# A change to a kernel

A Trainium2 kernel in raw Bass. Each change is traced through the code before it is run; then its result is given, and at the end why.

## The inputs

From the reference program:

~~~python
D_MODEL = 2048
BATCH = 1
SEQ = 256
DEPTH = 1
GRID_W = 64
D_ATTN = D_MODEL // 2
HEAD_DIM = 128
N_ATTN_HEADS = D_ATTN // HEAD_DIM
WIN_R = 8
WIN_C = 16
D_REC = D_MODEL - D_ATTN
REC_BLOCKS = 8
REC_BLOCK_W = D_REC // REC_BLOCKS
CONV_W = 4
C_RG = 8.0
D_IN_PROJ = 3 * D_ATTN + 2 * D_REC
D_FF = -(-8 * D_MODEL // (3 * 256)) * 256
D_PLE = 256
EPS = 1e-6
NEG_INF = -1e9
GLA_HEADS = 4
GLA_DK = 64
GLA_DV = 128
GLA_GATE_RANK = 16
GLA_TAU = 16.0
GLA_CHUNK = 64
DIL_HEADS = 12
DIL_PATTERNS = ((128, 1), (512, 4), (2048, 16))
ROPE_THETA = 500000.0
ROPE_DIM = HEAD_DIM // 4
MASK_VALUE = -1e30
PEER_HEADS = 8
PEER_NKEYS = 128
PEER_NEXPERTS = PEER_NKEYS * PEER_NKEYS
PEER_QDIM = 256
PEER_TOPK = 16
PEER_TOKEN_BLOCK = 128
GLA_QK_W = GLA_HEADS * GLA_DK
GLA_V_W = GLA_HEADS * GLA_DV
DIL_W = DIL_HEADS * HEAD_DIM
MIX_W = GLA_V_W + DIL_W
IN_SPLITS = (GLA_QK_W, GLA_QK_W, GLA_V_W, GLA_GATE_RANK, GLA_GATE_RANK, GLA_V_W, DIL_W, DIL_W, DIL_W)
IN_W = sum(IN_SPLITS)
def setup_inputs(seed=0):
    out = dict(first_inputs(seed))
    for name, value in second_inputs(seed + 1).items():
        if name != "x":
            out[name + "_2"] = value
    return out
def setup_inputs(seed=0):
    import zlib
    import numpy as np
    out = dict(_drawn_inputs(seed))
    spreads = {}
    factors = {'rpb': 4.123,
     'b_rg_a': 8.0,
     'b_rg_i': 8.0,
     'g_attn_out': 3.862,
     'g_rec_out': 3.746,
     'g_mix_post': 2.938,
     'g_ffn_pre': 3.043,
     'g_ffn_post': 3.99,
     'g_ple_pre': 7.586,
     'g_ple_post': 4.067,
     'norm1_g_2': 5.567,
     'gla_up_f_2': 3.262,
     'gla_bias_f_2': 6.991,
     'gla_up_b_2': 3.577,
     'gla_bias_b_2': 7.076,
     'gla_out_g_2': 25.692,
     'q_norm_g_2': 8.0,
     'k_norm_g_2': 8.0,
     'norm2_g_2': 33.68}
    for name, (base, spread) in spreads.items():
        noise = np.random.default_rng([zlib.crc32(name.encode()), seed]).standard_normal(out[name].shape)
        drawn = base * np.exp(spread * noise) if base else spread * noise
        out[name] = jnp.asarray(drawn.astype(out[name].dtype))
    for name, factor in factors.items():
        out[name] = (out[name] * factor).astype(out[name].dtype)
    return out
~~~

## The kernel

This version passes the check below. Parts that the changes do not touch are left out, as marked.

~~~python
import numpy as np
import concourse.bass as bass
from concourse import mybir
from contextlib import ExitStack
F32 = mybir.dt.float32
F32R = mybir.dt.float32r
U32 = mybir.dt.uint32
BF16 = mybir.dt.bfloat16
ALU = mybir.AluOpType
ACT = mybir.ActivationFunctionType
AX = mybir.AxisListType
P = 128
T = 256
# ... lines 14 to 19 left out
NCH = 512
HD = 128
SCALE = HD ** -0.5
HEADS1 = 8
HEADS2 = 12
# ... lines 25 to 27 left out
PIECE = 1024
STAGES = [("in1", 80), ("out1", 32), ("ffn", 176), ("down", 88), ("gate", 32), ("in2", 96),
          ("out2", 32), ("query", 32), ("peer_down", 256), ("peer_up", 256)]
ROUND0, _n = {}, 0
for _name, _pieces in STAGES:
    ROUND0[_name] = _n // 4
# ... lines 34 to 36 left out
def after(name, pieces):
    return 4 * ROUND0[name] + pieces
# ... lines 39 to 51 left out
def shape_constants():
# ... lines 53 to 69 left out
    col = np.arange(64)
# ... lines 71 to 75 left out
    times = (gap <= 64).astype(np.float32) + (gap % 4 == 0) + (gap % 16 == 0)
    times = times.reshape(TT, P, T).transpose(1, 0, 2).astype(np.float32)
    dil = np.stack([np.where(times == 0, -1e30, 0.0), times], 1).astype(np.float32)
    return c, band, dil
def build(nc, stream, cols, cons, band, dil, x, rpb, w_gates, gains, p_t, w_proj, w_gd, up_fb,
          qk_gain, sub_keys, spill, out):
    ctx = ExitStack()
    with ctx:
# ... lines 84 to 87 left out
        def place(name, shape, at, dt=F32):
            return nc.alloc_sbuf_tensor_at(name, shape, dt, offset=base + at)
# ... lines 90 to 102 left out
        W_AT = RING_AT + 40960
        assert base + W_AT + 131072 <= nc.sbuf_usable_end, (base, nc.sbuf_usable_end)
        xx = place("xx", [P, KB, 2, T], X_AT, F32R)
        xh, xl = xx[:, :, 0, :], xx[:, :, 1, :]
# ... lines 107 to 111 left out
        Z_AT = W_AT + 40960
# ... lines 113 to 115 left out
        def col(name, i, n=1):
            o, _ = COLS[name]
            return cols_sb[:, o + i:o + i + n]
# ... lines 119 to 121 left out
        ps = ctx.enter_context(nc.psum_tensor("ps", [P, 8, 512], F32))
        loaded = [sem(f"loaded{k}") for k in range(4)]
        hi_done, unit_used, half_used = sem("hi_done"), sem("unit_used"), sem("half_used")
        lo_done = [sem(f"lo_done{k}") for k in range(4)]
        free_d, free_a = sem("free_d"), sem("free_a")
        x_hi, x_lo = sem("x_hi"), sem("x_lo")
# ... lines 128 to 138 left out
        at_s, at_b, at_m, at_e, at_p, at_t, at_c, at_o, at_f = (sem(n) for n in (
# ... lines 140 to 149 left out
        g_pe, g_dve, g_act = sem("gla_pe"), sem("gla_dve"), sem("gla_act")
        qk_reduced, qk_ms, qk_rt, qk_ready, qk_turned, q_copied, k_copied = (
            sem(n) for n in ("qk_reduced", "qk_ms", "qk_rt", "qk_ready",
                             "qk_turned", "q_copied", "k_copied"))
        got_dil, got_keys = sem("got_dil"), sem("got_keys")
# ... lines 155 to 198 left out
        CSP = 104
# ... lines 200 to 206 left out
        qn, kn, vn = (place(n, [P, TT, HEADS2 * HD], Z_AT + 12288 * k)
                      for k, n in enumerate(("qn", "kn", "vn")))
        qk_n = (qn, kn)
        GZ = Z_AT + 36864
        qa_t = place("qa_t", [P, 2, T], GZ)
        ka_t = place("ka_t", [P, 2, T], GZ + 2048)
        va = place("va", [P, TT, GLA_W], GZ + 4096)
        sra = place("sra", [P, TT, GLA_W], GZ + 8192)
        g1, g2, g3, g4 = (place(f"g{k + 1}", [P, 4, T], GZ + 12288 + 4096 * k) for k in range(4))
        kst = place("kst", [P, TT, 4, P], GZ + 12288)
        sc_t = place("sc_t", [P, 4, 512], GZ + 28672)
        state = place("state", [P, 2, 3, 2, P], GZ + 36864)
        o_n = place("o_n", [P, TT, GLA_W], GZ + 43008)
        sqt = place("sqt", [P, TT, NCH], GZ + 47104)
        rope_t = place("rope_t", [P, 4, 12, 16], GZ + 47104)
        qkg = place("qkg", [P, 2, HD], GZ + 51200)
        wgd = place("wgd", [P, KB, 32], GZ + 28672)
        wgd_h = place("wgd_h", [P, KB, 32], GZ + 28672 + 2048, F32R)
        wgd_l = place("wgd_l", [P, KB, 32], GZ + 28672 + 4096, F32R)
        gd_t = place("gd_t", [32, T], GZ + 28672 + 6400)
        up = place("up", [32, 512], GZ + 28672 + 7424)
        q_t2 = place("q_t2", [P, HEADS2, T], W_AT + 16384)
# ... lines 229 to 234 stand in the diff
        sc_rest = place("sc_rest", [P, 32, NKEY], W2_AT + 24576)
        cand = place("cand", [P, 16, 256], W2_AT)
        cand_rest = place("cand_rest", [P, 16, 256], W2_AT + 24576)
        pick = place("pick", [P, 256, 16], W2_AT + 24576)
        R_AT = W2_AT + 40960
        top = place("top", [P, 32, 16], R_AT)
# ... lines 241 to 295 left out
        def tr_slot(s):
            return ps[:, 4 + s % 4, (s // 4) * T:(s // 4) * T + T]
        @block.sync
        def _(sp):
# ... lines 300 to 308 left out
            for b in range(8):
                sp.wait_ge(fin_done, b + 1)
                tt, c = out_part(b)
                sp.dma_start(out[tt * P:(tt + 1) * P, c * NCH:(c + 1) * NCH],
                             hx_end[:, tt, c * NCH:(c + 1) * NCH]).then_inc(out_stored, 16)
# ... lines 314 to 331 left out
        def _(act):
# ... lines 333 to 336 left out
            def take_hi(i, k, first=False):
                if isinstance(i, int) and (i, k) in ahead:
                    return
                act.wait_ge(loaded[k], i * 16 + 16)
                if not first:
                    act.wait_ge(unit_used, i * 4 + (k - 3))
                nc.scalar.activation(hi[:, k, :], raw[:, k, :], ACT.Copy).then_inc(hi_done, 1)
            def take_ahead(i, *ks):
                for k in ks:
                    take_hi(i, k)
                    ahead.add((i, k))
            def norm(n, gain, following=None):
# ... lines 349 to 365 left out
                for kb in range(KB):
                    act.wait_ge(tr_done, 16 * n + kb + 1)
                    nc.scalar.activation(xh[:, kb, :], tr_slot(kb % 8), ACT.Copy,
                                         scale=col(gain, kb)).then_inc(x_hi, 1)
# ... lines 370 to 372 left out
            nc.scalar.activation(st(LAMW, 16), st(LAMW, 16), ACT.Exp, scale=-1.0).then_inc(soft_e, 1)
# ... lines 374 to 379 left out
            def tanh_group(g, n):
                z, which = g // 2, g % 2
# ... lines 382 to 386 left out
                nc.scalar.activation(to, ps[:, 4 + n // 2, (n % 2) * T:(n % 2) * T + T], ACT.Tanh,
                                     scale=0.5, bias=st(BA2 + 16 * which + 8 * z + n))\
                    .then_inc(tanh_done, 1)
            def decay(z, n):
# ... lines 391 to 398 left out
                nc.scalar.activation(th_a[:, z, n, :], th_a[:, z, n, :], ACT.Exp,
                                     scale=st(CSP + 16 + c), bias=st(CSP + 16 + c))\
# ... lines 401 to 405 left out
            def gelu(b):
                act.wait_ge(unit_used, after("in1", 18 + 2 * b))
                nc.scalar.activation(yg[:, b, :], t_bank(b % 4), ACT.Gelu_apprx_tanh)\
                    .then_inc(free_a, 1)
# ... lines 410 to 412 left out
            def attend(n0, heads, slots, times):
                s_sb, p_sb_, pt = slots
                def exps(h):
                    n = n0 + h
                    act.wait_ge(at_m, n + 1)
                    for qt in range(TT):
                        if times is None:
# ... lines 420 to 428 left out
                def copy_turned(h):
                    n = n0 + h
                    act.wait_ge(at_t, n + 1)
                    if h >= 2:
                        act.wait_ge(at_o, n - 1)
# ... lines 434 to 443 stand in the diff
                nc.scalar.activation(mo_r[:, branch, :], mo_r[:, branch, :], ACT.Sqrt)\
                    .then_inc(mo_rt, 1)
            def mo_split(branch):
                act.wait_ge(mo_ready, 1 + branch)
                src, kb0 = ((xc, 8), (attn_t, 0))[branch]
                for n in range(8):
                    nc.scalar.activation(xh[:, kb0 + n, :], src[:, n, :], ACT.Copy,
                                         scale=col("g_mo", kb0 + n)).then_inc(x_hi, 1)
            exps, copy_turned = attend(0, HEADS1, at1, None)
# ... lines 453 to 467 left out
            for h in range(HEADS1 - 2):
                task(57 + 4 * h, exps, h)
                task(59 + 4 * h, copy_turned, h)
            for u in range(4, 80):
                take_hi(u // 4, u % 4)
# ... lines 473 to 481 left out
            act.wait_ge(unit_used, after("in1", 80))
# ... lines 483 to 486 left out
            act.wait_ge(x_lo, 32)
            act.dma_start(gbc[:], gains[0]).then_inc(got_gain, 16)
            def post_squares(name):
                per = 22 if name == "down" else 8
                a0 = {"out1": 8, "down": 56}[name]
                def squares(where):
                    pair = where % 2
                    act.wait_ge(unit_used, after(name, per * (where + 1)))
                    if where >= 2:
                        act.wait_ge(free_a, a0 + where - 1)
# ... lines 497 to 500 left out
                    ins.then_inc(free_a, 1)
# ... lines 502 to 518 left out
            def silu(f, s):
                act.wait_ge(gate_summed, f + 1)
                act.wait_ge(prod_done, f - 1) if not isinstance(f, int) or f >= 2 else None
                nc.scalar.activation(sil[:, s, :], t_bank(4 + 2 * s), ACT.Silu).then_inc(free_a, 1)
# ... lines 523 to 560 left out
            def sigmoids(c):
                act.wait_ge(unit_used, after("gate", 8 * c + 8))
# ... lines 563 to 568 left out
                ins.then_inc(free_a, 1)
# ... lines 570 to 599 left out
            def decays():
# ... lines 601 to 603 left out
                for d in range(2):
                    nc.scalar.activation(st(GDEC + 8 * d, 8).rearrange("p (m c) -> p m c", c=4),
                                         last_of(d), ACT.Exp, scale=1.0 / 16)
                nc.scalar.activation(g4[:], g4[:], ACT.Exp, scale=1.0 / 16).then_inc(g_act, 1)
            def silu_r():
                act.wait_ge(unit_used, after("in2", 24))
                for tt in range(TT):
                    ins = nc.scalar.activation(sra[:, tt, :], ps[:, 2 + tt, :], ACT.Silu)
                ins.then_inc(free_a, 1)
            def qk_squares(c):
                act.wait_ge(unit_used, after("in2", 32 + 8 * c))
# ... lines 615 to 621 left out
                ins.then_inc(free_a, 1)
            def qk_root(which):
                act.wait_ge(qk_ms, which + 1)
                nc.scalar.activation(st(SRT, 24), st(SRT, 24), ACT.Sqrt).then_inc(qk_rt, 1)
            def o_squares():
# ... lines 627 to 629 left out
            def o_root():
                act.wait_ge(g_dve, 10)
                nc.scalar.activation(st(GRT, 8), st(GRT, 8), ACT.Sqrt).then_inc(g_act, 1)
            def q_copy(h):
                act.wait_ge(qk_turned, h + 1)
                nc.scalar.activation(q_t2[:, h, :], tr_slot(h % 8), ACT.Copy).then_inc(q_copied, 1)
# ... lines 636 to 647 stand in the diff
            act.wait_ge(g_pe, 7)
# ... lines 649 to 670 stand in the diff
                    take_hi(i + ROUND0["query"], k)
            act.wait_ge(spilled, 16)
            def expert_gelu(j, bank):
                if isinstance(j, int) and j >= GATE0:
                    act.wait_ge(down_summed, j - GATE0 + 1)
                    n, v = gated_before(j), expert_sum(j)
                else:
                    act.wait_ge(unit_used, j * 2 + after("peer_down", 2))
# ... lines 679 to 685 left out
                ins.then_inc(free_a, 1)
            r0 = ROUND0["peer_down"]
            def gelu_rounds(j0, r, first=False):
                for half in range(2):
                    for k in range(2):
                        take_hi(r + half, k)
                    if not (first and half == 0):
                        expert_gelu(j0 + (2 * half - 1), (2 * half - 1) % 4)
                    for k in range(2, 4):
                        take_hi(r + half, k)
                    expert_gelu(j0 + 2 * half, 2 * half)
            gelu_rounds(0, r0, True)
            with act.Fori(1, 7) as i:
# ... lines 699 to 708 left out
            act.wait_ge(unit_used, after("peer_up", 0))
            act.dma_start(hx_end[:], spill).then_inc(got_h, 16)
            def up_round(i, first=False, half=0):
                for k in range(4):
                    if not first:
                        act.wait_ge(unit_used, i * 4 + after("peer_up", k - 3))
# ... lines 715 to 717 left out
                    nc.scalar.activation(hg_h[:, k, :], h, ACT.Copy).then_inc(hh_done, 1)
# ... lines 719 to 727 left out
        def _(dve):
# ... lines 729 to 731 left out
            def norm(n, gain):
# ... lines 733 to 742 left out
                for kb in range(KB):
                    dve.wait_ge(x_hi, 16 * BUILD[n] + kb + 1)
                    V.scalar_tensor_tensor(out=xl[:, kb, :], in0=tr_slot(kb % 8),
                                           scalar=col(gain, kb), in1=xh[:, kb, :].bitcast(F32),
                                           op0=ALU.mult, op1=ALU.subtract).then_inc(x_lo, 1)
# ... lines 748 to 767 left out
            V.tensor_scalar(st(BA2, 32), col("b_a", 0, 32), 0.5, None, ALU.mult).then_inc(dch, 1)
# ... lines 769 to 772 left out
            def block_sum(b, to):
                dve.wait_ge(unit_used, after("in1", 2 * b + 2))
                V.tensor_reduce(to, both_sums(b % 4), AX.X, ALU.add).then_inc(free_d, 1)
            for n in range(8):
                block_sum(n, xr[:, n, 2:258])
                dve.wait_ge(free_d, n + 1)
# ... lines 779 to 800 left out
            def v_copy(c):
                dve.wait_ge(unit_used, after("in1", 40 + 8 * c))
                for tt in range(TT):
                    ins = V.tensor_copy(v_n[:, tt, c * NCH:(c + 1) * NCH], ps[:, 2 * c + tt, :])
                ins.then_inc(free_d, 1)
# ... lines 806 to 834 left out
            dve.wait_ge(free_a, 8)
# ... lines 836 to 838 left out
            def attend(n0, heads, slots, bias_of, times):
                s_sb, p_sb_, pt = slots
                def first(h):
# ... lines 842 to 845 left out
                    V.scalar_tensor_tensor(
                        out=s_sb[:, h % 2], in0=ps[:, 4 + h % 2, :].rearrange(
                            "p (a b) -> p a b", a=2), scalar=SCALE if times is None else 1.0,
                        in1=bias_of(h), op0=ALU.mult, op1=ALU.add).then_inc(at_b, 1)
# ... lines 850 to 871 left out
            def head_out(h):
                dve.wait_ge(at_o, h + 1)
# ... lines 874 to 884 left out
            def mo_mean(branch):
                dve.wait_ge(mo_sum, branch + 1)
                V.tensor_scalar(mo_r[:, branch, :], ps[:, SUM_BANK[branch], 0:T], 1.0 / 1024, EPS,
                                ALU.mult, ALU.add).then_inc(mo_ms, 1)
# ... lines 889 to 894 left out
            def mo_lo(branch, blocks):
                src, kb0 = ((xc, 8), (attn_t, 0))[branch]
                for n in blocks:
                    dve.wait_ge(x_hi, 16 + 8 * branch + n + 1)
                    V.scalar_tensor_tensor(out=xl[:, kb0 + n, :], in0=src[:, n, :],
                                           scalar=col("g_mo", kb0 + n),
                                           in1=xh[:, kb0 + n, :].bitcast(F32), op0=ALU.mult,
                                           op1=ALU.subtract).then_inc(x_lo, 1)
# ... lines 903 to 929 left out
            def post_chunks(name, n):
                dve.wait_ge(got_gain, 16 * (n + 1))
                for c in range(4):
                    dve.wait_ge(free_a, {"out1": 8, "down": 56}[name] + c + 1)
# ... lines 934 to 941 left out
                    ins.then_inc(free_d, 1)
                chain.wait()
            def post(n, frees):
                dve.wait_ge(free_d, frees)
# ... lines 946 to 954 left out
            def hidden(f, s, first=False):
                dve.wait_ge(unit_used, f * 4 + after("ffn", 2))
                V.tensor_reduce(t_bank(4 + 2 * s), both_sums(2 * s), AX.X, ALU.add)\
                    .then_inc(gate_summed, 1)
                dve.wait_ge(unit_used, f * 4 + after("ffn", 4))
                V.tensor_reduce(t_bank(5 + 2 * s), both_sums(2 * s + 1), AX.X, ALU.add)\
                    .then_inc(up_summed, 1)
                dve.wait_ge(free_a, f + 13)
# ... lines 963 to 970 left out
                V.tensor_tensor(hid_l[:, bass.ds(f, 1), :].rearrange("p a t -> p (a t)")
# ... lines 972 to 974 left out
                                ALU.subtract).then_inc(free_d, 1)
                dve.wait_ge(free_d, f + 31)
# ... lines 977 to 983 left out
            for c in range(4):
                dve.wait_ge(free_a, 60 + c + 1)
# ... lines 986 to 1006 left out
            V.tensor_tensor(wgd_l[:], wgd[:], wgd_h[:].bitcast(F32), ALU.subtract).then_inc(g_dve, 1)
            dve.wait_ge(g_pe, 1)
            V.tensor_copy(gd_t[:], ps[0:32, 4, 0:T]).then_inc(g_dve, 1)
            def t_copy(b, to):
                dve.wait_ge(unit_used, after("in2", 2 * b + 2))
                V.tensor_reduce(to, both_sums(b), AX.X, ALU.add).then_inc(free_d, 1)
# ... lines 1013 to 1038 left out
            def n_copy(n, to):
                dve.wait_ge(unit_used, after("in2", 16 + 8 * n))
                for tt in range(TT):
                    ins = V.tensor_copy(to(tt), ps[:, 2 * (n % 2) + tt, :])
                ins.then_inc(free_d, 1)
            def qk_chunk(c):
                dve.wait_ge(free_a, 66 + c)
                n_copy(2 + c, lambda tt: qk_n[c // 3][:, tt, (c % 3) * NCH:(c % 3 + 1) * NCH])
            def qk_reduce(c):
                dve.wait_ge(free_a, 66 + c)
# ... lines 1049 to 1055 left out
            def qk_mean(which):
                dve.wait_ge(qk_reduced, 3 * which + 3)
                if which:
                    dve.wait_ge(qk_ready, 1)
                V.tensor_scalar(st(SRT, 24), st(SSQ + 24 * which, 24), 1.0 / HD, EPS, ALU.mult,
                                ALU.add).then_inc(qk_ms, 1)
            def qk_normalise(which):
                dve.wait_ge(qk_rt, which + 1)
                inv = st(SSQ + 24 * which, 24)
                link(V.reciprocal(inv, st(SRT, 24)))
                if which == 0:
                    link(V.tensor_scalar(inv, inv, SCALE, None, ALU.mult))
                full = qk_n[which][:].rearrange("p a (h e) -> p (a h) e", e=HD)
                link(V.tensor_tensor(full, full, inv.unsqueeze(2).to_broadcast([P, 24, HD]),
                                     ALU.mult))
                link(V.tensor_tensor(full, full, qkg[:, which, :].unsqueeze(1).to_broadcast(
                    [P, 24, HD]), ALU.mult))
                for tt in range(TT):
                    v = qk_n[which][:, tt, :].rearrange("p (h e) -> p h e", e=HD)
                    x1, x2 = v[:, :, 0:16], v[:, :, 16:32]
                    cos, sin = (con(n)[:, 16 * tt:16 * tt + 16].unsqueeze(1).to_broadcast(
                        [P, 12, 16]) for n in ("cos", "sin"))
                    for k, (a, b) in enumerate(((x1, cos), (x2, sin), (x2, cos), (x1, sin))):
                        chain.inc(V.tensor_tensor(rope_t[:, k], a, b, ALU.mult))
                    chain.wait()
                    chain.inc(V.tensor_tensor(x1, rope_t[:, 0], rope_t[:, 1], ALU.subtract))
                    ins = V.tensor_tensor(x2, rope_t[:, 2], rope_t[:, 3], ALU.add)
                    if tt == 0:
                        link(ins)
                ins.then_inc(qk_ready, 1)
# ... lines 1086 to 1115 left out
            def states(d):
                dve.wait_ge(g_pe, 5 + d)
                for n in range(3):
                    c = n if d == 0 else 3 - n
                    for half in range(2):
                        at, m = inc_at(d, c, half), 2 * d + half
                        for hd in range(2):
                            rows = slice(64 * hd, 64 * hd + 64)
                            add = at[rows, hd * P:(hd + 1) * P]
# ... lines 1125 to 1141 left out
            qk_normalise(0)
# ... lines 1143 to 1153 left out
            link(V.tensor_reduce(st(GSS, 8), g3[:].rearrange("p a (b e) -> p (a b) e", e=HD),
                                 AX.X, ALU.add))
            V.tensor_scalar(st(GRT, 8), st(GSS, 8), 1.0 / HD, EPS, ALU.mult, ALU.add)\
                .then_inc(g_dve, 1)
            qk_chunk(5)
            qk_reduce(5)
            qk_mean(1)
            dve.wait_ge(g_act, 5)
            link(V.reciprocal(st(GSS, 8), st(GRT, 8)))
            o_v = o_n[:].rearrange("p a (h e) -> p (a h) e", e=HD)
# ... lines 1164 to 1184 stand in the diff
            first(0)
# ... lines 1186 to 1200 stand in the diff
                    ins.then_inc(free_d, 1)
            dve.wait_ge(h_new, 8)
            norm(4, "g_n2")
            for b in range(KB):
                dve.wait_ge(unit_used, after("query", 2 * b + 2))
                V.tensor_reduce(qry_t[:, b, :], both_sums(b % 4), AX.X, ALU.add)\
                    .then_inc(free_d, 1)
# ... lines 1208 to 1272 left out
            for part in range(2):
                dve.wait_ge(gate_split, 2 * part + 1)
                V.tensor_tensor(gate_rest[:], gate_rest[:] if part else ps[:, 6, 0:T],
                                gate_t[:, :, part], ALU.subtract).then_inc(gate_split, 1)
# ... lines 1277 to 1294 left out
            def gate_block(j):
                n = gated_before(j)
                dve.wait_ge(free_a, 72 + j)
# ... lines 1298 to 1300 left out
            def block_sums(j):
                dve.wait_ge(unit_used, after("peer_down", 2 * j + 2))
                if j >= GATE0 + 2:
                    dve.wait_ge(free_a, 70 + j)
# ... lines 1305 to 1307 left out
            def gate_tokens(m):
                dve.wait_ge(gmat_done, m + 1)
                j = GATE0 + m + 1
                dve.wait_ge(free_a, 71 + j)
# ... lines 1312 to 1341 left out
            def add_residual(b):
                tt, c = out_part(b)
                v = hx_end[:, tt, c * NCH:(c + 1) * NCH]
                V.tensor_tensor(v, ps[:, b, :], v, ALU.add).then_inc(fin_done, 1)
# ... lines 1346 to 1349 left out
            dve.wait_ge(unit_used, after("peer_up", 128))
# ... lines 1351 to 1355 left out
            dve.wait_ge(unit_used, PIECES)
# ... lines 1357 to 1359 left out
        def _(pe):
# ... lines 1361 to 1371 left out
            def t_block(i, k0, bank, norm=None, wide=True):
                for half in range(2):
                    if norm is not None:
                        turn(norm, (range(12), range(12, KB))[half])
                        pe.wait_ge(x_lo, 16 * BUILD[norm] + 8 + 8 * half)
                    k = k0 + half
                    for j in range(8):
                        if j % 4 == 0:
                            ready(i, k, j // 4)
                        kb = 8 * half + j
# ... lines 1382 to 1389 left out
                        if j == 7:
                            ins.then_inc(unit_used, 1)
            def n_piece(i, k, pair, kb0, first, last, a=None):
                ah, al = a or (xh, xl)
                for j in range(2):
                    ready(i, k, j)
                    for tt in range(TT):
                        act_ = [m[:, kb0 + j, tt * P:(tt + 1) * P] for m in (ah, al)]
                        w = [m[:, s, j * NCH:(j + 1) * NCH] for m, s in ((hi, k), (lo, k % 2))]
                        ins = exact(ps[:, 2 * pair + tt, :], act_, w, NCH, first and j == 0,
                                    last and j == 1)
                    ins.then_inc((half_used, unit_used)[j], 1)
            def n_chunk(i, pair, norm=None, between=None):
                for q in range(8):
                    if norm is not None and q % 4 == 0:
                        turn(norm, (range(12), range(12, KB))[q // 4])
                        pe.wait_ge(x_lo, 16 * BUILD[norm] + 8 + 2 * q)
                    if between and q == 4:
                        between()
                    n_piece(i + q // 4, q % 4, pair, 2 * q, q == 0, q == 7)
            BUILD = [0, 2, 3, 4, 6]
            def turn(n, kbs):
                for kb in kbs:
                    if kb % 8 == 0:
                        pe.wait_ge(xn_done, 4 * n + 2 + kb // 4)
                    if kb >= 4:
                        pe.wait_ge(x_lo, 16 * BUILD[n] + kb - 3)
# ... lines 1417 to 1423 left out
            def gates(g):
                z, which = g // 2, g % 2
# ... lines 1426 to 1434 left out
            for b in range(16):
                if b >= 12:
                    pe.wait_ge(free_a, b - 11)
                elif b >= 4:
                    pe.wait_ge(free_d, b - 3)
# ... lines 1440 to 1442 left out
            for c in range(2):
                pe.wait_ge(free_a, 6 + 2 * c)
# ... lines 1445 to 1452 left out
            def attend(n0, heads, slots, q_of, k_of, v_of, exp_sem):
# ... lines 1454 to 1471 left out
                def heads_out(h):
# ... lines 1473 to 1478 left out
                    ins.then_inc(at_o, 1)
# ... lines 1480 to 1484 left out
            for m in range(16):
                pe.wait_ge(free_d, 9 + m // 2 if m < 4 else 10 + m - 3)
# ... lines 1487 to 1489 left out
                if m >= 2 and m % 2 == 0:
                    pe.wait_ge(free_d, 10 + m)
# ... lines 1492 to 1496 left out
            pe.wait_ge(free_d, 26)
# ... lines 1498 to 1501 left out
            pe.wait_ge(at_b, HEADS1)
# ... lines 1503 to 1508 left out
            def both(d0, a0):
                def free(c):
                    if c >= 2:
                        pe.wait_ge(free_d, d0 + c - 1)
                        pe.wait_ge(free_a, a0 + c - 1)
                return free
            pe.wait_ge(x_lo, 32)
            pe.wait_ge(free_a, 8)
            pe.wait_ge(mo_ms, 2)
            n_stage("out1", both(26, 8))
            pe.wait_ge(free_a, 12)
            r0 = ROUND0["ffn"]
            def ffn_blocks(i, first=False):
                for s in range(2):
                    pe.wait_ge(free_a, i * 2 + (11 + s))
                    t_block(i * 2 + (r0 + s), 0, 2 * s, norm=1 if first and s == 0 else None)
                    pe.wait_ge(free_d, i * 2 + (29 + s))
# ... lines 1526 to 1529 left out
            pe.wait_ge(free_d, 74)
            pe.wait_ge(free_a, 56)
            r0 = ROUND0["down"]
            with pe.Fori(0, 2) as i:
                for c in range(2):
                    pe.wait_ge(free_d, i * 2 + (73 + c))
                    pe.wait_ge(free_a, i * 2 + (55 + c))
# ... lines 1537 to 1547 left out
            for c in range(4):
                if c == 0:
                    pe.wait_ge(free_d, 78)
                    pe.wait_ge(free_a, 60)
                elif c >= 2:
                    pe.wait_ge(free_a, 60 + c - 1)
# ... lines 1554 to 1559 left out
            pe.wait_ge(free_a, 64)
# ... lines 1561 to 1600 left out
            def gla_out():
                pe.wait_ge(g_dve, 8)
                for tt in range(TT):
                    for h in range(4):
# ... lines 1605 to 1611 left out
                        for c in (2 * tt, 2 * tt + 1):
                            for d in range(2):
                                before = c - 1 if d == 0 else 2 - c
                                if before < 0:
                                    continue
                                half = slice(64 * (c % 2), 64 * (c % 2) + 64)
                                ins = plain(ps[half, bank, at_:at_ + P],
                                            g2[rows, 2 * d + h // 2, 64 * c:64 * c + 64],
# ... lines 1620 to 1628 stand in the diff
                            pe.wait_ge(q_copied, n - 3)
                        else:
                            pe.wait_ge(k_copied, n - 3 - HEADS2)
                    for tt in range(TT):
                        ins = M.transpose(tr_slot(n % 8)[:, tt * P:(tt + 1) * P],
# ... lines 1634 to 1643 stand in the diff
                n_chunk(r0 + 2 + 2 * n, n % 2)
                if n in then:
                    then[n]()
# ... lines 1647 to 1679 stand in the diff
                t_block(ROUND0["query"] + b // 2, 2 * (b % 2), b % 4, norm=4 if b == 0 else None)
            def scores_of_keys(tt):
                for r in range(16):
                    ins = plain(ps[:, 4 + r // 4, (r % 4) * P:(r % 4 + 1) * P],
                                qry_t[:, r, tt * P:(tt + 1) * P], keys_t[:, r, :], True, True)
                ins.then_inc(key_scores, 1)
            pe.wait_ge(free_d, 111)
            pe.wait_ge(got_keys, 16)
            scores_of_keys(0)
            r0 = ROUND0["peer_down"]
            def down_blocks(i, after_block=None, wide=False, summed=False):
                for j in range(4):
                    if summed:
                        pe.wait_ge(down_summed, i * 4 + (j - 3 - GATE0))
                    else:
                        pe.wait_ge(free_a, i * 4 + (71 + j - 3))
# ... lines 1696 to 1700 left out
            with pe.Fori(1, 3) as i:
# ... lines 1702 to 1704 left out
            with pe.Fori(3, 8) as i:
# ... lines 1706 to 1731 left out
            def up_piece(i, k, half, first=False, last=False):
                pe.wait_ge(hl_done, i * 4 + (k + 1))
                for n in range(2):
                    ready(i + r0, k, n)
                    for tt in range(TT):
                        ins = exact(ps[:, 4 * half + 2 * tt + n, :],
                                    [m[:, k, tt * P:(tt + 1) * P] for m in (hg_h, hg_l)],
                                    [m[:, q, n * NCH:(n + 1) * NCH]
                                     for m, q in ((hi, k), (lo, k % 2))], NCH, first, last)
                        if tt == 1:
                            ins.then_inc((half_used, unit_used)[n], 1)
            r0 = ROUND0["peer_up"]
# ... lines 1744 to 1746 left out
            with pe.Fori(1, 31) as i:
# ... lines 1748 to 1753 left out
            with pe.Fori(33, 63) as i:
                for k in range(4):
                    up_piece(i, k, 1)
            for k in range(4):
                up_piece(63, k, 1, last=k == 3)
def pieces_t(w, blocks):
    w = w.reshape(2, 8, P, -1, P)[:, :, :, blocks]
    return w.transpose(3, 0, 2, 1, 4).reshape(-1, P, PIECE)
# ... lines 1762 to 1767 stand in the diff
            gla_up_f_2, gla_bias_f_2, gla_up_b_2, gla_bias_b_2, gla_out_g_2, q_norm_g_2,
            k_norm_g_2, w_out_2, norm2_g_2, peer_w_query_2, peer_sub_keys_2, peer_down_2,
            peer_up_2):
    c, band, dil = shape_constants()
    win, win2 = w_in[0], w_in_2[0]
    gate_up = np.stack([pieces_t(w_ffn_gate[0], np.arange(FB)).reshape(FB, 2, P, PIECE),
                        pieces_t(w_ffn_up[0], np.arange(FB)).reshape(FB, 2, P, PIECE)], 1)
    rest = np.concatenate([win2[:, 512:1024], win2[:, 1056:]], 1)
    down = peer_down_2[0].reshape(P, NKEY, 2, 8, P).transpose(1, 2, 4, 3, 0)
    up = peer_up_2[0].reshape(P, NKEY, 2, PIECE).transpose(2, 1, 0, 3)
    stream = np.concatenate([
        pieces_t(win, np.r_[24:40]), pieces_n(win, 2048, 2),
# ... lines 1780 to 1786 stand in the diff
    def columns(*vectors):
        return np.concatenate([v.reshape(-1, P) for v in vectors]).T
    cols = columns(g_mix_pre, g_ffn_pre, g_ple_pre, norm1_g_2, norm2_g_2, g_attn_out, g_rec_out,
                   gla_out_g_2, conv_w, conv_b, b_rg_a, b_rg_i, lam, gla_bias_f_2, gla_bias_b_2)
    col_, row = np.arange(64), np.arange(4)
    gap = col_[None, :] - col_[:, None] + 15
# ... lines 1793 to 1795 left out
    wide = wide.transpose(1, 3, 0, 2, 4).reshape(TT, P, HEADS1, T).transpose(1, 2, 0, 3)
# ... lines 1797 to 1800 left out
    return {
# ... lines 1802 to 1808 left out
        "w_gates": np.concatenate([w_rg_a[0].reshape(16, P, P), w_rg_i[0].reshape(16, P, P)])
        .transpose(1, 0, 2),
        "gains": gains,
        "p_t": p[0, 0].T.reshape(2, P, T).transpose(1, 0, 2),
        "w_proj": w_ple_proj[0].reshape(2, P, D).transpose(1, 0, 2),
        "w_gd": win2[:, 1024:1056].reshape(KB, P, 32).transpose(1, 0, 2),
# ... lines 1815 to 1834 left out
~~~

## The check

Each version is built for the chip and then run in the instruction-level simulator with its race detector on. The run must end, and the outputs must be finite and agree with the reference within bounds. A version can fail by a data race, a semaphore race, a deadlock, NaN or inf, wrong values, a read of memory that it has not written, or a refusal by the build. The simulator fills memory that was never written with NaN and refuses most reads of bytes that still belong to an earlier tile.

## Change 1, to the kernel above

~~~diff
--- before.py
+++ after.py
@@ -229,6 +229,11 @@
         k_t2 = place("k_t2", [P, HEADS2, T], W_AT + 28672)
         dil_sb = place("dil_sb", [P, 2, TT, T], GZ + 12288)
         at2 = [place(f"at2_{i}", [P, 2, TT, T], GZ + 16384 + 4096 * i) for i in range(3)]
+        xg = place("xg", [P, 4, 2, T], GZ, F32R)
+        xq = place("xq", [P, HEADS2, 2, T], Z_AT, F32R)
+        ATT0, ATT_PIECES = 80, 32
+        def att_out(s):
+            return (s - 16) // 2, s % 2
         W2_AT = W_AT + 65536
         qry_t = place("qry_t", [P, KB, T], W2_AT)
         keys_t = place("keys_t", [P, KB, NKEY], W2_AT + 16384)
@@ -434,10 +439,6 @@
                     nc.scalar.activation(pt[:, h % 2, :, :],
                                          ps[:, 6, :].rearrange("p (a b) -> p a b", a=2),
                                          ACT.Copy).then_inc(at_c, 1)
-                    if times is not None:
-                        act.wait_ge(at_o, n + 1)
-                        nc.scalar.activation(xh[:, 4 + h, :], ps[:, 7, 0:T], ACT.Copy)\
-                            .then_inc(x_hi, 1)
                 return exps, copy_turned
             def mo_root(branch):
                 act.wait_ge(mo_ms, branch + 1)
@@ -636,12 +637,12 @@
             act.wait_ge(got_in2, 48)
             nc.scalar.activation(wgd_h[:], wgd[:], ACT.Copy).then_inc(g_act, 1)
             tasks = {11: [(log_sigmoid_parts,)], 15: [(decays,)], 27: [(silu_r,)],
-                     61: [(qk_root, 0)], 69: [(o_squares,)], 72: [(o_root,)], 83: [(qk_root, 1)]}
+                     61: [(qk_root, 0)], 69: [(o_squares,)], 72: [(o_root,)], 77: [(qk_root, 1)]}
             for c in range(6):
                 tasks[35 + 8 * c] = [(qk_squares, c)]
             for h in range(HEADS2):
                 tasks[75].append((q_copy, h))
-            for u in range(96):
+            for u in range(ATT0 + 4):
                 take_hi(ROUND0["in2"] + u // 4, u % 4)
                 for f, *a in tasks.get(u, []):
                     f(*a)
@@ -649,22 +650,34 @@
             act.dma_start(dil_sb[:], dil).then_inc(got_dil, 16)
             for kb in range(4):
                 act.wait_ge(g_pe, 8 + kb)
-                nc.scalar.activation(xh[:, kb, :], tr_slot(kb), ACT.Copy, scale=col("g_gla", kb))\
+                nc.scalar.activation(xg[:, kb, 0, :], tr_slot(kb), ACT.Copy, scale=col("g_gla", kb))\
                     .then_inc(x_hi, 1)
+            def att_hi(s):
+                u = ATT0 + s
+                if s < ATT_PIECES:
+                    take_hi(ROUND0["in2"] + u // 4, u % 4)
+            def head_hi(h):
+                act.wait_ge(at_o, HEADS1 + h + 1)
+                nc.scalar.activation(xq[:, h, 0, :], ps[:, 7, 0:T], ACT.Copy).then_inc(x_hi, 1)
             exps, copy_turned = attend(HEADS1, HEADS2, at2, dil_sb)
+            att_hi(4)
+            att_hi(5)
+            att_hi(6)
             exps(0)
             for h in range(HEADS2):
                 if h + 1 < HEADS2:
                     exps(h + 1)
                 copy_turned(h)
-                if 1 <= h <= 4:
-                    take_ahead(ROUND0["out2"], h - 1)
-            act.dma_start(keys_t[:], sub_keys).then_inc(got_keys, 16)
+                att_hi(7 + 2 * h)
+                head_hi(h)
+                att_hi(8 + 2 * h)
+            att_hi(ATT_PIECES - 1)
             nc.scalar.activation(st(WARM), ones[:, 0:1], ACT.Sqrt)
-            with act.Fori(1, 8) as i:
+            with act.Fori(4, 8) as i:
                 for k in range(4):
                     take_hi(i + ROUND0["out2"], k)
             norm(4, "g_n2", "query")
+            act.dma_start(keys_t[:], sub_keys).then_inc(got_keys, 16)
             act.dma_start(spill, hx[:]).then_inc(spilled, 16)
             with act.Fori(1, 8) as i:
                 for k in range(4):
@@ -1164,21 +1177,19 @@
             link(V.tensor_tensor(o_v, o_v, st(GSS, 8).unsqueeze(2).to_broadcast([P, 8, HD]),
                                  ALU.mult))
             V.tensor_tensor(o_n[:], o_n[:], sra[:], ALU.mult).then_inc(g_dve, 1)
-            n_copy(8, lambda tt: vn[:, tt, 0:NCH])
             qk_normalise(1)
-            n_copy(9, lambda tt: vn[:, tt, NCH:2 * NCH])
+            for kb in range(4):
+                dve.wait_ge(x_hi, 80 + kb + 1)
+                V.scalar_tensor_tensor(out=xg[:, kb, 1, :], in0=tr_slot(kb), scalar=col("g_gla", kb),
+                                       in1=xg[:, kb, 0, :].bitcast(F32), op0=ALU.mult,
+                                       op1=ALU.subtract).then_inc(x_lo, 1)
             for h in range(HEADS2):
                 dve.wait_ge(qk_turned, HEADS2 + h + 1)
                 V.tensor_copy(k_t2[:, h, :], tr_slot((HEADS2 + h) % 8)).then_inc(k_copied, 1)
-            n_copy(10, lambda tt: vn[:, tt, 2 * NCH:3 * NCH])
-            for kb in range(4):
-                dve.wait_ge(x_hi, 80 + kb + 1)
-                V.scalar_tensor_tensor(out=xl[:, kb, :], in0=tr_slot(kb), scalar=col("g_gla", kb),
-                                       in1=xh[:, kb, :].bitcast(F32), op0=ALU.mult,
-                                       op1=ALU.subtract).then_inc(x_lo, 1)
+            n_copy(8, lambda tt: vn[:, tt, 0:NCH])
             def head_out2(h):
                 dve.wait_ge(x_hi, 80 + 4 + h + 1)
-                V.tensor_tensor(xl[:, 4 + h, :], ps[:, 7, 0:T], xh[:, 4 + h, :].bitcast(F32),
+                V.tensor_tensor(xq[:, h, 1, :], ps[:, 7, 0:T], xq[:, h, 0, :].bitcast(F32),
                                 ALU.subtract).then_inc(x_lo, 1)
             dve.wait_ge(got_dil, 16)
             first, second = attend(HEADS1, HEADS2, at2, lambda h: dil_sb[:, 0], dil_sb[:, 1])
@@ -1186,15 +1197,19 @@
             for h in range(HEADS2):
                 if h + 1 < HEADS2:
                     first(h + 1)
+                if h == 2:
+                    n_copy(9, lambda tt: vn[:, tt, NCH:2 * NCH])
+                if h == 6:
+                    n_copy(10, lambda tt: vn[:, tt, 2 * NCH:3 * NCH])
                 second(h)
                 if h:
                     head_out2(h - 1)
             head_out2(HEADS2 - 1)
             for c in range(4):
-                dve.wait_ge(unit_used, after("out2", 8 * c + 8))
+                dve.wait_ge(unit_used, after("out2", (15, 16, 24, 32)[c]))
                 for tt in range(TT):
                     v = hx[:, tt, c * NCH:(c + 1) * NCH]
-                    ins = V.tensor_tensor(v, ps[:, 2 * (c % 2) + tt, :], v, ALU.add)
+                    ins = V.tensor_tensor(v, ps[:, 2 * ((c + 1) % 2) + tt, :], v, ALU.add)
                     if c == 3:
                         ins.then_inc(h_new, 1)
                 if c < 3:
@@ -1620,9 +1635,9 @@
                                             state[rows, d, before, h // 2, :], False, True,
                                             skip_group_check=True)
                 ins.then_inc(g_pe, 1)
-            def turn_qk(which):
+            def turn_qk(which, heads=range(HEADS2)):
                 pe.wait_ge(qk_ready, which + 1)
-                for h in range(HEADS2):
+                for h in heads:
                     n = HEADS2 * which + h
                     if n >= 4:
                         if n - 4 < HEADS2:
@@ -1634,10 +1649,10 @@
                                           qk_n[which][:, tt, h * P:(h + 1) * P], ident)
                     ins.then_inc(qk_turned, 1)
             waits = [(80, 0), (82, 0), (83, 0), (0, 65), (84, 66), (85, 67), (86, 68), (87, 69),
-                     (88, 70), (89, 71), (90, 0)]
+                     (88, 70)]
             then = {1: scores_in_chunks, 3: turn_key_states, 4: lambda: increments(0),
                     5: lambda: increments(1), 6: gla_out}
-            for n in range(11):
+            for n in range(9):
                 for s_, v_ in zip((free_d, free_a), waits[n]):
                     if v_:
                         pe.wait_ge(s_, v_)
@@ -1647,33 +1662,66 @@
                 if n == 7:
                     pe.wait_ge(g_dve, 9)
                     turn_qk(0)
-                if n == 9:
-                    turn_qk(1)
             pe.wait_ge(g_dve, 11)
-            pe.wait_ge(k_copied, HEADS2)
+            pe.wait_ge(q_copied, HEADS2)
             for kb in range(4):
                 for tt in range(TT):
                     ins = M.transpose(tr_slot(kb)[:, tt * P:(tt + 1) * P],
                                       o_n[:, tt, kb * P:(kb + 1) * P], ident)
                 ins.then_inc(g_pe, 1)
+            def out2_inputs(q):
+                if q < 2:
+                    return (xg[:, :, 0, :], xg[:, :, 1, :]), 2 * q
+                return (xq[:, :, 0, :], xq[:, :, 1, :]), 2 * q - 4
+            def out2_piece(i, k, c, q):
+                a, kb0 = out2_inputs(q)
+                n_piece(i, k, (c + 1) % 2, kb0, q == 0, q == 7, a)
+            def att_piece(s):
+                u = ATT0 + s
+                i, k = ROUND0["in2"] + u // 4, u % 4
+                if s < 16:
+                    if s == 0:
+                        pe.wait_ge(free_d, 89)
+                        pe.wait_ge(free_a, 71)
+                    if s == 8:
+                        pe.wait_ge(free_d, 90)
+                    q = s % 8
+                    n_piece(i, k, (s // 8 + 1) % 2, 2 * q, q == 0, q == 7)
+                else:
+                    q, c = att_out(s)
+                    if q == 0:
+                        pe.wait_ge(free_d, 91 + c)
+                    pe.wait_ge(x_lo, 80 + 2 * q + 2)
+                    out2_piece(i, k, c, q)
+            att_piece(0)
             pe.wait_ge(x_lo, 84)
-            pe.wait_ge(free_d, 92)
+            turn_qk(1, range(4))
+            att_piece(1)
+            turn_qk(1, range(4, 8))
+            att_piece(2)
+            turn_qk(1, range(8, HEADS2))
+            att_piece(3)
+            pe.wait_ge(k_copied, HEADS2)
             scores, turned, heads_out = attend(
                 HEADS1, HEADS2, at2, lambda h: q_t2[:, h, :], lambda h: k_t2[:, h, :],
                 lambda h, kt: vn[:, kt, h * P:(h + 1) * P], lambda h: pe.wait_ge(x_lo, 84 + h))
             scores(0)
             scores(1)
+            att_piece(4)
             for h in range(HEADS2):
                 turned(h)
+                att_piece(5 + 2 * h)
                 if h + 2 < HEADS2:
                     scores(h + 2)
                 heads_out(h)
-            pe.wait_ge(x_lo, 96)
+                att_piece(6 + 2 * h)
+            for s in range(5 + 2 * HEADS2, ATT_PIECES):
+                att_piece(s)
             r0 = ROUND0["out2"]
-            for c in range(4):
-                if c >= 2:
-                    pe.wait_ge(free_d, 92 + c - 1)
-                n_chunk(r0 + 2 * c, c % 2)
+            for c in range(2, 4):
+                pe.wait_ge(free_d, 92 + c - 1)
+                for q in range(8):
+                    out2_piece(r0 + 2 * c + q // 4, q % 4, c, q)
             for b in range(KB):
                 if b >= 4:
                     pe.wait_ge(free_d, 95 + b - 3)
@@ -1762,6 +1810,9 @@
 def pieces_n(w, first, chunks):
     w = w[:, first:first + chunks * NCH].reshape(-1, 2, P, chunks, NCH)
     return w.transpose(3, 0, 2, 1, 4).reshape(-1, P, PIECE)
+def pieces_two(w):
+    w = w[:, 0:2 * NCH].reshape(-1, 2, P, 2, NCH)
+    return w.transpose(0, 3, 2, 1, 4).reshape(-1, P, PIECE)
 def lay_out(x, p, g_mix_pre, w_in, rpb, conv_w, conv_b, w_rg_a, b_rg_a, w_rg_i, b_rg_i, lam,
             g_attn_out, g_rec_out, w_out, g_mix_post, g_ffn_pre, w_ffn_gate, w_ffn_up, w_ffn_down,
             g_ffn_post, g_ple_pre, w_ple_gate, w_ple_proj, g_ple_post, norm1_g_2, w_in_2,
@@ -1780,7 +1831,8 @@
         pieces_t(win, np.stack([np.arange(8), np.arange(8, 16)], 1).reshape(-1)),
         pieces_n(w_out[0], 0, 4), gate_up.reshape(-1, P, PIECE), pieces_n(w_ffn_down[0], 0, 4),
         pieces_n(w_ple_gate[0], 0, 4), pieces_t(win2[:, 0:512], np.arange(4)),
-        pieces_n(rest, 0, 11), pieces_n(w_out_2[0], 0, 4),
+        pieces_n(rest, 0, 11), pieces_two(w_out_2[0]),
+        pieces_n(w_out_2[0], 2 * NCH, 2),
         pieces_t(peer_w_query_2[0], np.arange(KB)), down.reshape(-1, P, PIECE),
         up.reshape(-1, P, PIECE)])
     assert stream.shape[0] == PIECES
~~~

### Trace

1. Hunks in order.
 - Placement: `xg` at GZ, `xq` at Z_AT, plus `ATT0`, `ATT_PIECES`, `att_out`.
 - ACT `copy_turned` loses its copy of bank 7 into `xh`.
 - ACT tasks: `qk_root, 1` moves from 83 to 77, and the loop stops after u = 83.
 - ACT attention: `xg` hi halves, `att_hi`, `head_hi`; `Fori(4, 8)`; the `keys_t` DMA goes after `norm(4)`.
 - DVE: `xg` lo now precedes the k copies; `n_copy(8)` follows them; 9 and 10 move into the head loop; residual waits and banks change.
 - PE: `turn_qk` takes a head range; chunks 9 and 10 and half of out2 become `att_piece`.
 - Host: `pieces_two` reorders the first 16 out2 pieces.

2. Space under `xq`. It takes 12*2*256*4 = 24576 bytes from Z_AT, exactly `qn` and `kn` (12288 each); `vn` starts at Z_AT+24576. Can a head overwrite a q or k row still unread? `head_hi(0)` waits `at_o` 9, and that matmul follows every `turn_qk` transpose on PE, whose matmuls complete in program order. Closed.

3. Space under `xg`. It takes 4*2*256*4 = 8192 bytes at GZ, covering `qa_t`, `ka_t` and `va` (GZ+4096 to GZ+8192). ACT writes only after `g_pe` 8, issued after `gla_out` on PE. `sra` at GZ+8192 is untouched, and `dil_sb` at GZ+12288 is clear. The dil DMA is issued earlier than before, over `g1`/`kst`. The `act.wait_ge(g_pe, 7)` just ahead of it follows `gla_out`, and ACT has passed `o_root`, which waited `g_dve` 10.

4. Later tenants. `qry_t` spans Z_AT+24576 to Z_AT+40960, so it overlays `xg` blocks 0 and 1. `keys_t` spans GZ+4096 to GZ+12288, so it overlays blocks 2 and 3. Out2 chunks 2 and 3 still read `xg` after attention. Would the key DMA land under them? It now follows `norm(4)`, whose ACT loop waits `tr_done` for transposes that PE issues after all out2 matmuls. `qry_t` is written after a query piece. Both closed; `got_keys` is still awaited before `scores_of_keys(0)`.

5. Weight order. In2 has 8 + 88 pieces, so chunk 9 starts at 80. s = 0..15 are chunks 9 and 10; s = 16..31 are out2 pieces 0..15. `pieces_two` reshapes to (q, j, P, c, n) and transposes to (q, c, P, j, n), so piece 0 is q0 c0 and piece 1 is q0 c1. `att_out(16)` gives (0, 0) and `att_out(31)` gives (7, 1), which agree. The remaining 16 pieces are chunks 2 and 3, rounds 4..7, matching both `Fori(4, 8)` and `r0 + 2 * c + q // 4`. Inputs: q1 reads `xg` 2, 3; q2 reads `xq` 0, 1; q7 reads `xq` 10, 11.

6. Counts. Old waits put chunk n's evacuation at free_d 82+n: 5 of qk gives 89, then 90, 91, 92. s = 0 writes banks 2, 3 after 89 and free_a 71. s = 8 writes banks 0, 1 after 90. s = 16 (c0) takes banks 2, 3 after 91, and s = 17 (c1) banks 0, 1 after 92. `n_copy(9)` reads banks 2, 3 and `n_copy(10)` banks 0, 1, so the pairs fit. Each bank holds one open group, so interleaving c0 with c1 clears nobody's bits; the Trainium skill gives `first_mm` the whole bank and quadrants written, no other bank.

7. Transpose slots. PE waits `g_dve` 11 and `q_copied` 12, then turns `o_n` into slots 0..3, banks 4..7. K heads 0..3 use slots 4..7 in those same banks. Does PE write while ACT or DVE reads? `pe.wait_ge(x_lo, 84)` precedes them. n = 16 waits `k_copied` 1, freeing bank 4; n = 20 waits 5. `k_copied` 12 precedes `scores(0)`. Closed.

8. Early ACT order. `qk_root(1)` at 77 needs `qk_ms` 2. That needs `qk_squares(5)` (task 75), and DVE passes `qk_chunk(5)` with chunk 7 finished. The q copies at 75 need `turn_qk(0)`, which follows chunk 7. Taking u = 77 needs 74 pieces used, which PE reaches in chunk 8 with 72..75 already taken. Taking 83 needs chunk 8 finished. No cycle. DVE then waits `x_hi` 81; PE reaches `o_n` after `g_dve` 11, signalled before `qk_normalise(1)`.

9. Attention loop, first trips. ACT takes s = 4, 5, 6 against pieces 0, 1, 2 done; PE does 0..3 during `turn_qk(1)`. PE at h = 0: `turned(0)`, 5, `scores(2)`, `heads_out(0)`, 6. ACT at h = 0: `att_hi(7)` needs 3 done, `head_hi(0)` needs `heads_out(0)`, `att_hi(8)` needs 4 done. At PE h = 1, pieces 7 and 8 are both available. In general piece 5+2h is taken in ACT trip h-1, and `att_hi(7+2h)` needs 3+2h, which PE finished in trip h-1.

10. Middle trips. DVE at h = 2 runs `first(3)` then `n_copy(9)`: s = 7 and `scores(3)` are both in PE trip 1. At h = 6 it runs `first(7)` then `n_copy(10)`: s = 15 and `scores(7)` are in PE trip 5. Could PE block at s = 17 for free_d 92 before feeding DVE? DVE's inputs are already issued. No cycle.

11. V reads. `heads_out(0)`, (4), (8) read `vn` columns from `n_copy` 8, 9, 10. The explicit free_d 92 before `scores(0)` is gone. The copies precede `first(0)`, `second(2)`, `second(6)` on DVE, ahead of the head's own probabilities. The bodies of `second` and `turned` are left out. VectorE is strict FIFO in the skill's account, and `n_copy` itself signals only its second copy, so a later signal covers earlier writes if `turned(h)` awaits `second(h)`. For heads 1 up to 11 the printed `x_lo` 84+h adds a DVE signal from `head_out2(h-1)`, after `second(h)`, which covers heads 4 and 8. For head 0, the chain through `at_t` and `at_c` must carry it; a transpose of probabilities needs DVE's or ACT's result, itself behind `first(0)` and so behind `n_copy(8)`.

12. Last trips. s = 28 needs `x_lo` 94, met by 95 at `heads_out(11)`. s = 30, 31 need 96 from `head_out2(11)`, which needs `head_hi(11)`; ACT issues it, then takes 30 and 31 against 26 and 27 done. `x_hi` ends at 80+4+12 = 96, the base norm 4 expects.

13. Residual. Chunk 0 finishes at s = 30, out2 piece 15; chunk 1 at 16; then 24 and 32. Banks `2 * ((c + 1) % 2)` match the writer. Chunks 2, 3 wait 93, 94. Bank 7: `heads_out(h)` waits `x_lo` 84+h, after both the ACT and DVE reads of the previous head.

14. Operands: `xg` and `xq` are F32R like `xx`; DVE takes one PSUM input each time. `xh` is no longer overwritten while chunks 9 and 10 read it; norm 4 follows.

15. No fault was found. The riskiest access is head 0's `vn` read without its free_d wait; `n_copy(8)` ahead of `first(0)` in DVE's queue closes it. Next is `keys_t` over `xg`, closed by the DMA's place after `norm(4)`. The forecast is a pass, with some doubt for the left-out lo and attention bodies.

Verdict before the run: it passes the check (chance of passing: 85 in 100).

### Result

The version passed the check.

## Why change 1 passed

A near version failed with a data race:

~~~text
PsumBankConflict: PSUM bank conflict (core 0): Activation READ(ps) and the earlier PE WRITE(ps) both use PSUM bank 4, partitions 0-31, and nothing orders them: the earlier instruction is PE instruction #7399 and engine Activation is only synchronized with PE instructions through #7379.
Prior Instruction I-11330 :  PE Matmult out=[dt.float32@ps_set+2432:[[4096, 128], [1, 128]]] in=[dt.float32@cons_sb_49_set:[[960, 128], [1, 128]], dt.float32@kn_95_set+1536:[[3072, 128], [1, 128]]] start_tensor_calc=True stop_tensor_calc=True is_transpose=True tile_size=(128, 128) tile_position=(0, 0)  update:S[qk_turned]++1
[cut]
~~~

From that version to this one:

~~~diff
--- before.py
+++ after.py
@@ -662,7 +662,7 @@
             exps, copy_turned = attend(HEADS1, HEADS2, at2, dil_sb)
             att_hi(4)
-            exps(0)
             att_hi(5)
             att_hi(6)
+            exps(0)
             for h in range(HEADS2):
                 if h + 1 < HEADS2:
@@ -1179,5 +1179,4 @@
             V.tensor_tensor(o_n[:], o_n[:], sra[:], ALU.mult).then_inc(g_dve, 1)
             qk_normalise(1)
-            n_copy(8, lambda tt: vn[:, tt, 0:NCH])
             for kb in range(4):
                 dve.wait_ge(x_hi, 80 + kb + 1)
@@ -1188,4 +1187,5 @@
                 dve.wait_ge(qk_turned, HEADS2 + h + 1)
                 V.tensor_copy(k_t2[:, h, :], tr_slot((HEADS2 + h) % 8)).then_inc(k_copied, 1)
+            n_copy(8, lambda tt: vn[:, tt, 0:NCH])
             def head_out2(h):
                 dve.wait_ge(x_hi, 80 + 4 + h + 1)
@@ -1695,10 +1695,11 @@
                     out2_piece(i, k, c, q)
             att_piece(0)
+            pe.wait_ge(x_lo, 84)
             turn_qk(1, range(4))
-            pe.wait_ge(x_lo, 84)
+            att_piece(1)
             turn_qk(1, range(4, 8))
-            att_piece(1)
+            att_piece(2)
             turn_qk(1, range(8, HEADS2))
-            att_piece(2)
+            att_piece(3)
             pe.wait_ge(k_copied, HEADS2)
             scores, turned, heads_out = attend(
@@ -1707,5 +1708,4 @@
             scores(0)
             scores(1)
-            att_piece(3)
             att_piece(4)
             for h in range(HEADS2):
~~~

Eight `o_n` transposes, two to a slot, fill slots 0..3, in the first halves of banks 4..7. ACT reads them into `xg[:, kb, 0, :]`, then DVE into `xg[:, kb, 1, :]`. K heads 0..3 (n = 12..15) go to slots 4..7, the second halves of those same banks. `turn_qk` itself waits there only for `qk_ready` and `q_copied`, neither of which follows those reads, so `pe.wait_ge(x_lo, 84)` before `turn_qk(1, range(4))` must keep PE out. Each DVE subtraction follows its own ACT copy through `dve.wait_ge(x_hi, 80 + kb + 1)`, so 84 covers both readers.

The near version had that wait after the first four heads. Its message names a PE transpose from `kn_95_set+1536` (head 0, tt = 1) to `ps_set+2432`, which is 2048 + 256 + 128: bank 4, slot 4. The Activation read is not identified; likely it is the `xg` copy of `tr_slot(0)`.

The rule comes from the message and from the PSUM skill page: two engines on one bank and quadrant must be ordered, whatever the columns. By that page the near version's overlap would be a `PSUM_COLLISION` on trn2 (not run). The earlier wait adds no cycle: from PE, ACT and DVE need only work issued ahead of it, the `o_n` transposes last.

The trace in hindsight. The forecast was right. Step 7 decided it: it put the `o_n` slots and K heads 0..3 in the same banks and closed the question with `pe.wait_ge(x_lo, 84)`. Step 11 rested on the left-out bodies of `second` and `turned` for head 0's `vn` read, though step 15 ranked it riskiest; the pass settles that doubt for the simulator only. The riskier place, by the near version's run, was step 7's.

To carry over. When transposes are moved earlier into the other halves of PSUM banks, check by bank and not by slot that every engine still reading there has signalled before the first write.
